# A change to a kernel

A Trainium2 kernel in raw Bass. Each change is traced through the code before it is run; then its result is given, and at the end why.

## The inputs

From the reference program:

~~~python
D_MODEL = 1024
BATCH = 1
SEQ = 256
DEPTH = 2
GRID_W = 64
CTX_LEN = 256
N_EVEN = (DEPTH + 1) // 2
N_ODD = DEPTH // 2
C_HYENA = D_MODEL // 2
C_NA = D_MODEL - C_HYENA
NA_HEAD_DIM = 32
NA_HEADS = C_NA // NA_HEAD_DIM
NA_WIN_R = 8
NA_WIN_C = 16
NA_QB = 16
NA_BAND = NA_QB + NA_WIN_C
HYENA_ORDER = 2
HYENA_SHORT = 3
HYENA_EMB = 33
HYENA_BANDS = (HYENA_EMB - 1) // 2
HYENA_FILTER_HID = 64
HYENA_FAST_DECAY = 0.3
HYENA_SLOW_DECAY = 1.5
HYENA_TARGET = 1e-2
F_GROUPS = 4
D_FF = 2816
N_EXPERTS = 8
TOP_K = 2
D_FF_EXPERT = 3584
N_MOD = 6
EPS = 1e-6
NEG_INF = -1e30
N_MIXERS = 2
N_RET = (DEPTH + 1) // 2
N_S5 = DEPTH // 2
RET_HEADS = 4
RET_DK = D_MODEL // RET_HEADS
RET_DV = 2 * RET_DK
RET_QK = RET_HEADS * RET_DK
RET_V = RET_HEADS * RET_DV
RET_PROJ = 2 * RET_QK + 2 * RET_V
RET_CHUNK = 128
ROPE_BASE = 10000.0
S5_GROUP = 16
S5_GROUPS = D_MODEL // S5_GROUP
S5_STATE = 64
DT_MIN = 1e-3
DT_MAX = 1e-1
CONV_W = 3
_drawn_inputs = setup_inputs
def setup_inputs(seed=0):
    out = dict(first_inputs(seed))
    for name, value in second_inputs(seed + 1).items():
        if name != "x":
            out[name + "_2"] = value
    return out
def setup_inputs(seed=0):
    import zlib
    import numpy as np
    out = dict(_drawn_inputs(seed))
    spreads = {}
    factors = {'hy_f_b1': 2.96,
     'hy_f_b2': 3.605,
     'na_rpb': 4.767,
     's5_lam_re_2': 64.0,
     's5_log_dt_2': 120.672,
     's5_b_re_2': 192.016,
     's5_b_im_2': 23.382,
     's5_c_re_2': 172.856,
     's5_c_im_2': 25.269,
     'ffn_conv_b_2': 5.171,
     'final_norm_g_2': 22.693,
     'hy_f_freq': 3.258,
     's5_lam_im_2': 5.511,
     'hy_short_b': 2.702,
     'b_router': 2.708}
    for name, (base, spread) in spreads.items():
        noise = np.random.default_rng([zlib.crc32(name.encode()), seed]).standard_normal(out[name].shape)
        drawn = base * np.exp(spread * noise) if base else spread * noise
        out[name] = __import__('jax').numpy.asarray(drawn.astype(out[name].dtype))
    for name, factor in factors.items():
        out[name] = (out[name] * factor).astype(out[name].dtype)
    return out
~~~

## The kernel

This version passes the check below. Parts that the changes do not touch are left out, as marked.

~~~python
import math
from contextlib import ExitStack
import numpy as np
import concourse.bass as bass
from concourse import mybir
F32 = mybir.dt.float32
F32R = mybir.dt.float32r
I32 = mybir.dt.int32
U32 = mybir.dt.uint32
ACT = mybir.ActivationFunctionType
ALU = mybir.AluOpType
AX = mybir.AxisListType
P = 128
D = 1024
KD = D // P
SEQ = 256
TT = SEQ // P
# ... lines 18 to 21 left out
CH = 512
# ... lines 23 to 26 left out
GRID_W = 64
GRID_R = SEQ // GRID_W
WIN_R, WIN_C = 8, 16
RPB_R, RPB_C = 2 * WIN_R - 1, 2 * WIN_C - 1
HEADS = 16
HEAD_DIM = 32
# ... lines 33 to 53 left out
    def step(self, ins, sem=None):
        sem = sem or self.own
        self.n[sem.name] = self.n.get(sem.name, 0) + 1
        ins.then_inc(sem, 1)
        return sem, self.n[sem.name]
    def link(self, ins, sem=None):
# ... lines 60 to 70 left out
        self.earlier, self.done_earlier = earlier, done_earlier
        self.first = {}
        for i, it in enumerate(items):
# ... lines 74 to 97 left out
def build(nc, A, out):
    with ExitStack() as ctx:
# ... lines 100 to 102 left out
        def sem(name):
            if name not in sems:
                sems[name] = ctx.enter_context(nc.semaphore(name))
            return sems[name]
# ... lines 107 to 158 left out
        ident = sb("ident", [P, P])
# ... lines 160 to 166 left out
        PS = [ctx.enter_context(nc.psum_tensor(f"bank{i}", [P, BANK], F32)) for i in range(8)]
# ... lines 168 to 180 left out
        def bank(i, a=None):
            return PS[i][:, :] if a is None else PS[i][:, :].rearrange("p (a b) -> p a b", a=a)
        def over(ap, n):
            return ap.unsqueeze(1).to_broadcast([ap.shape[0], n, ap.shape[1]])
        def along(ap, n):
            return ap.unsqueeze(2).to_broadcast([ap.shape[0], ap.shape[1], n])
        short_w = vec[:, 24:60].rearrange("p (t m) -> p t m", t=3)
        short_b = vec[:, 60:72]
        skip = vec[:, 72:80]
        lam_re, lam_im, log_dt, s5_d = vec[:, 80:112], vec[:, 112:144], vec[:, 144:176], vec[:, 176:184]
        conv_w = [vec[:, 184 + 66 * l:250 + 66 * l].rearrange("p (t m) -> p t m", t=3) for l in range(2)]
        conv_b = [vec[:, 316 + 22 * l:338 + 22 * l] for l in range(2)]
        ss, std, rinv = small[:, 126:130], small[:, 2:4], small[:, 4:6]
        csil = small[:, 6:30]
        sk_rn = small[:, 30:38]
        rsum, rsum_inv = small[:, 38:70], small[:, 70:102]
        mx = small[:, 102:104]
        bn6 = small[:, 104:116].rearrange("p (t s) -> p t s", t=2)
        bn2 = small[:, 116:120].rearrange("p (t s) -> p t s", t=2)
        gstd, grstd = small[:, 120:122], small[:, 122:124]
        std_ctx, rinv_ctx = small[:, 130:132], small[:, 132:134]
        pick_row = small[:, 134:136]
        def ada_part(i):
            return AD[:, D * i:D * (i + 1)]
        ZC = at(0, HY_CHUNKS, SEQ)
        ACX = at(0, D)
        GX = at(2 * D, D)
        QT = at(3072, 4, SEQ)
        KT = at(4096, 4, SEQ)
        KCT = at(5120, 4, SEQ)
        V = at(6144, TT, CH)
        VC = at(7168, TT, CH)
        FW3 = at(3072, 4 * CH, parts=HY_HID)
        FEATS = at(5120, SEQ, parts=HY_EMB)
        FW1 = at(5376, HY_HID, parts=HY_EMB)
        FW2 = at(5440, HY_HID, parts=HY_HID)
        FV = at(5504, 4, parts=HY_HID)
        FA = [at(5632 + 256 * i, SEQ, parts=HY_HID) for i in range(5)]
        YT = at(8192, KD, SEQ)
        CX = at(8192, TT, D)
        HCT = at(8192, KD, SEQ)
        KS = at(10240, 2, 4, CH)
        ABS = AD[:, 2 * D:6 * D].rearrange("p (o t d n) -> p o t d n", o=2, t=TT, d=2)
        DFTF = at(14336, TT, 2 * SEQ)
        IDFT = at(15360, 4, SEQ)
        FH = at(16384, TT, 4, CH)
        DFTB = at(20480, TT, 2 * SEQ)
        DEC = at(21504, TT, CH)
        BIA = [at(off, 4, GRID_R, GRID_W) for off in (16384, 17408, 18432, 19456, 13312, 14336, 15360, 20480)]
        WIN = at(21568, GRID_W)
        NS = [at(10240 + 512 * i, 512) for i in range(2)]
        NP = [at(11264 + 512 * i, 512) for i in range(2)]
# ... lines 233 to 238 stand in the diff
        HYT = [at(20544 + 512 * i, CH) for i in range(2)]
        XT_MIX = at(18496, BANK)
        NFT = at(21632, CH)
        eps = small[:, 124:125]
        HID = at(0, FF_CHUNKS, SEQ)
        SIL = [at(5632 + 512 * i, 2, SEQ) for i in range(2)]
        XT = at(6656, BANK)
        GC = [at(7168 + 512 * i, 2, SEQ) for i in range(2)]
        SPREADS = [(0, 0), "ctx", (0, 1), (0, 2), (1, 0), (1, 1), (1, 2), (2, 0), (2, 1), (2, 2), (3, 0), (3, 1), (3, 2)]
        BY_ACT = ((2, 0), (3, 1), (3, 2))
        def spread_at(which):
            return SPREADS.index(which) + 1
        def mod_evacs(which):
            n = spread_at(which)
            alone = sum(w in BY_ACT for w in SPREADS[:n])
            return 2 * n + 2 * alone, 2 * (n - alone)
        def mod_row(a, g):
            return MODR[:, g, :] if a < 3 else G[:, BANK * (g % 2):BANK * (g % 2) + BANK]
        FOD = at(8192, TT, 2 * SEQ)
        FOL = at(9216, 2, TT, SEQ)
        FAB = at(10240, TT, 4, 2 * SEQ)
        FYT = at(14336, KD, SEQ)
        def bcast(row):
            return row.partition_broadcast(P)
        NORM = {n: i for i, n in enumerate(["hy", "ctx", "ffn", "four", "moe", "fin0", "ret", "cf0", "s5", "cf1", "fin1"])}
        TURN = {n: i for i, n in enumerate(["hy", "ctx", "ffn", "four", "moe", "ret", "cf0", "s5", "cf1"])}
        GB_LOADS = {n: i for i, n in enumerate(["hy", "ctx", "ffn", "four", "moe", "fin0", "fin1"])}
        RET_TILES = 2 * RET_HEADS
        HID_FFN, HID_CF = 0, [FF // 256, 2 * (FF // 256)]
        GAIN_USES = {"ffn": 2, "four": 3, "moe": 4, "fin0": 5, "fin1": 9}
        def parts(name, at_byte, off, *shape):
            return nc.alloc_sbuf_tensor_at(name, [P, *shape], F32R, offset=at_byte + 4 * off)
        E8 = EXPERTS
        NARROW, WIDE, EXTRA = 64, P, 32
        FULL = WIDE + EXTRA
        MAX_ROUNDS = E8 + SEQ * 2 // (FULL + 1)
        COLS = MAX_ROUNDS + 1
        NEXT = 2 * COLS
        CAND = 2 * E8
        SPLIT = 4
        HALF = TILE // 2
        WH = [parts(f"w_high{i}", arena_at, HALF * i, HALF) for i in range(SPLIT)]
        WL = [parts(f"w_low{i}", arena_at, HALF * (SPLIT + i), HALF) for i in range(SPLIT)]
        MHTH = [parts(f"hidden_high{i}", arena_at, 8192 + 512 * i, 4, P) for i in range(2)]
        MHTL = [parts(f"hidden_low{i}", arena_at, 9216 + 512 * i, 4, P) for i in range(2)]
        MHTN = [at(10240 + 256 * i, 2, P) for i in range(2)]
        MHTX = [at(10752 + P * i, P) for i in range(2)]
        XGF = at(11008, KD, NARROW)
        XGX = at(11520, KD, EXTRA)
        XGH = parts("tokens_high", ad_at, 0, KD, P)
        XGL = parts("tokens_low", ad_at, D, KD, P)
# ... lines 290 to 386 left out
        def moe_tensor(pe, mod_rows):
# ... lines 388 to 398 left out
            pe.wait_ge(sem("modr_ready"), 7)
            pe.matmul(PS[4][:, 0:1], ident[:, :], ones[:, 0:1], start=True, stop=True).then_inc(sem("w_used"), USED_FREE)
            pe.matmul(PS[4][:, 1:2], ident[:, :], ones[:, 0:1], start=True, stop=True).then_inc(sem("tile_used"), RING)
# ... lines 402 to 407 left out
            def turn_gates():
                for i, pg in enumerate((PGW, PGN)):
                    for t in range(TT):
                        mm = pe.transpose(PS[3][:, SEQ * i + P * t:SEQ * i + P * t + P], pg[:, t, :], ident[:, :])
# ... lines 412 to 415 left out
            pe.wait_ge(sem("modr_ready"), 8)
# ... lines 417 to 419 left out
            def narrow(g):
                pe.wait_ge(sem("xg_low"), g + 1)
                for c in range(MOE_STEPS):
# ... lines 423 to 438 left out
                    if 1 <= c <= MOE_CHUNKS:
# ... lines 440 to 444 left out
                        for b in range(2):
                            o = SEQ * ((c - 1) % 2) + P * b
                            mm = pe.transpose(PS[7][:, o:o + P], MS[(c - 1) % 2][:, P * b:P * b + P], ident[:, :])
# ... lines 448 to 479 left out
            def wide(g, j):
# ... lines 481 to 519 left out
                for t in range(TT):
                    mm = pe.transpose(PS[3][:, SEQ + P * t:SEQ + P * t + P], PGX[:, t, :], ident[:, :])
                mm.then_inc(sem("extra_gathered"), 1)
                pe.wait_ge(sem("extra_x"), j + 1)
                for c in range(MOE_STEPS):
# ... lines 525 to 532 left out
                    if 1 <= c <= MOE_CHUNKS:
# ... lines 534 to 538 left out
                        pe.transpose(PS[3][:, P:2 * P], MSX[(c - 1) % 2], ident[:, :])
                        for q in range(4):
                            mm = pe.transpose(PS[7][:, P * q:P * q + P], MS[(c - 1) % 2][:, P * q:P * q + P], ident[:, :])
# ... lines 542 to 571 left out
            pe.matmul(PS[2][:, 0:1], ident[:, :], ones[:, 0:1], start=True, stop=True).then_inc(sem("moe_done"), 1)
            pe.wait_ge(sem("moe_added"), 1)
        def moe_scalar(act, ch):
# ... lines 575 to 577 left out
            def tokens_high():
                for i in range(2):
                    act.activation(XGF[:, 4 * i:4 * i + 4, :], bank(i, 4)[:, :, 0:NARROW], ACT.Copy)
                for i in range(2):
                    ins = act.activation(XGH[:, 4 * i:4 * i + 4, :], bank(i, 4), ACT.Copy)
# ... lines 583 to 595 left out
            def narrow(g):
                now, after = experts_of(g)
                i = 0
                for c in range(MOE_STEPS):
# ... lines 600 to 611 left out
                    if 1 <= c <= MOE_CHUNKS:
# ... lines 613 to 616 left out
                        act.activation(MHTN[(c - 1) % 2], PS[7][:, o:o + SEQ].rearrange("p (b n) -> p b n", b=2), ACT.Copy)\
# ... lines 618 to 621 left out
            def wide(g, j):
                now, after = experts_of(g)
                def split(kind, c, first=0, last=4):
                    for q in range(first, last):
# ... lines 626 to 631 left out
                        act.activation(WH[half % SPLIT][:, :], slot(moe_first + i)[:, HALF * (half % 2):HALF * (half % 2) + HALF], ACT.Copy)\
# ... lines 633 to 642 left out
                def hidden_high(c):
                    if 1 <= c <= MOE_CHUNKS:
# ... lines 645 to 648 left out
                        act.activation(MHTX[(c - 1) % 2], PS[3][:, P:2 * P], ACT.Copy)
                        act.activation(MHTH[(c - 1) % 2][:, :, :], bank(7, 4), ACT.Copy).then_inc(sem("hid_high"), 1)
                act.wait_ge(sem("extra_gathered"), 2 * j + 1)
                act.activation(XGX, PS[1][:, 0:SEQ].rearrange("p (k n) -> p k n", k=KD), ACT.Copy).then_inc(sem("extra_x"), 1)
# ... lines 653 to 674 left out
            act.activation(GT1[:, 0, :], M8[:, 0, :], ACT.Copy).then_inc(sem("ring_free"), 1)
# ... lines 676 to 885 left out
        def s5_step(i):
            t, pair = divmod(i, S5_PAIRS)
            return t, pair // 2, pair % 2, 2 * pair
# ... lines 889 to 933 left out
        def ret_turn_evac(act, ch, h):
            for t in range(TT):
                act.wait_ge(sem("ret_turned"), 2 * h + t + 1)
                ch.step(act.activation(OTT[:, 4 * h:4 * h + 4, P * t:P * t + P], bank(4 + t, 4), ACT.Copy), sem("ott_ready"))
# ... lines 938 to 947 left out
        def s5_vector(dve, ch, tt, ts, stt, to_period, gain_of, scale_shift, turn_evac, mod_ready, mod_here):
            link = ch.link
            mag, ar, ai, nr, den, fr, fi, t0, t1 = (SP[:, i, :] for i in range(3, 12))
            gain_of("s5", "scale", ada_part(1))
# ... lines 952 to 985 left out
            stt(CFI, CTMP[0], -1.0, CFI, ALU.mult, ALU.subtract, sem("s5_c"))
            tt(CFR, CFR, CTMP[1], ALU.subtract, sem("s5_c"))
            ts(NCFR, CFR, -1.0, None, ALU.mult, s=sem("s5_c"))
            def skip_term(g):
# ... lines 990 to 993 left out
                stt(SU, UT[:, q, P * t:P * t + P], s5_d[:, q:q + 1], PS[2 + g % 2][:, 0:P], ALU.mult, ALU.add, sem("s5_du"))
# ... lines 995 to 1034 left out
            gain_of("cf1", "scale", ada_part(4))
# ... lines 1036 to 1072 left out
        def _(pool):
# ... lines 1074 to 1077 left out
            pool.dma_start(ident[:, :], A["t_ident"]).then_inc(sem("ident_landed"), 16)
# ... lines 1079 to 1092 left out
            def bias_load(gi):
                t, h0 = gi // 4, 4 * (gi % 4)
                for rr in range(2):
                    for h in range(4):
                        off = ((h0 + h) * RPB_R + WIN_R - 1 - (2 * t + rr)) * RPB_C + WIN_C - GRID_W
                        src = bass.AP(A["na_rpb"].tensor, off, [[1, GRID_W], [RPB_C, GRID_R], [1, GRID_W]])
# ... lines 1099 to 1127 left out
        def _(pe):
            def turn(name, b=0):
                i = TURN[name]
                for t in range(TT):
                    pe.wait_ge(sem("norm_h"), 2 * i + t + 1)
                    for half in range(2):
                        for q in range(4):
                            k = 4 * half + q
                            mm = pe.transpose(PS[b + 2 * t + half][:, P * q:P * q + P], H[:, t, P * k:P * k + P], ident[:, :])
# ... lines 1137 to 1149 left out
            def mod_spread(a, g, which, b=0):
                pe.wait_ge(sem("modr_ready"), 3 * a + g + 1)
# ... lines 1152 to 1282 left out
            pe.wait_ge(sem("abs_sum"), 2)
            pe.wait_ge(sem("pool_filled"), 3)
            turned("ctx")
            for o in range(2):
                for c in range(4):
                    mm = pe.matmul(PS[6][:, 4 * o + c:4 * o + c + 1], ABS[:, o, 0, 0, P * c:P * c + P], ones[:, 0:1], start=True, stop=True)
            mm.then_inc(sem("filter_out"), 1)
            base = sa.first["q_in"]
            for j in range(2):
                sa.need(pe, base + j)
                columns(sa, base + j, 4 + j, HT).then_inc(sa.done, 1)
            base = sa.first["k_in"]
            for j in range(2):
                if j:
                    pe.wait_ge(sem("zc_ready"), 6)
                else:
                    pe.wait_ge(sem("filter_ready"), 12)
                sa.need(pe, base + j)
                columns(sa, base + j, 6 if j == 0 else 0, HT)
                columns(sa, base + j, 7 if j == 0 else 1, HCT).then_inc(sa.done, 1)
            base = sa.first["v_in"]
            pe.wait_ge(sem("qkv_ready"), 2)
            for h in range(2):
                sa.need(pe, base + h)
                w = cols_of(base + h, 4)
                for s in range(4):
                    src = HT if s < 2 else HCT
                    for k in range(4):
                        mm = pe.matmul(bank(2 + s), src[:, 4 * h + k, P * (s % 2):P * (s % 2) + P], w[:, k, :],
                                       start=h + k == 0, stop=h == 1 and k == 3)
                mm.then_inc(sa.done, 1)
            pe.wait_ge(sem("idft_landed"), 16)
            for o in range(2):
                if o == 0:
                    pe.wait_ge(sem("zc_ready"), 6)
                    pe.wait_ge(sem("qkv_ready"), 10)
                else:
                    pe.wait_ge(sem("hy_out"), 4)
                for t in range(TT):
                    for c in range(4):
                        mm = pe.transpose(PS[t][:, P * c:P * c + P], ZC[:, c, P * t:P * t + P], ident[:, :])
                    mm.then_inc(sem("hy_turned"), 1)
                pe.wait_ge(sem("hy_vt"), 2 * (o + 1))
                for i in range(4):
                    for t in range(TT):
                        mm = pe.matmul(bank(2 + i), DFTF[:, t, P * i:P * i + P], VT[:, t, :], start=t == 0, stop=t == 1)
                mm.then_inc(sem("hy_spec"), 1)
                mod_rows(sa, 0, 1 + o, 0, KD, 1)
                pe.wait_ge(sem("hy_prod"), o + 1)
                for c in range(4):
                    for i in range(4):
                        mm = pe.matmul(PS[6 + c // 2][:, SEQ * (c % 2):SEQ * (c % 2) + SEQ], YF[:, i, P * c:P * c + P], IDFT[:, i, :],
# ... lines 1335 to 1348 stand in the diff
                for kc in range(4):
                    v = V if kc < 2 else VC
                    mm = pe.matmul(PS[4 + t][32 * (h % 4):32 * (h % 4) + 32, P * (h // 4):P * (h // 4) + P],
                                   v[:, kc % 2, 32 * h:32 * h + 32], NPT[it % 2][:, kc, :], start=kc == 0, stop=kc == 3)
                mm.then_inc(sem("na_out"), 1)
# ... lines 1354 to 1366 stand in the diff
                for kc in range(4):
                    mm = pe.transpose(PS[2 + it % 2][:, P * kc:P * kc + P], NP[it % 2][:, P * kc:P * kc + P], ident[:, :])
# ... lines 1369 to 1376 stand in the diff
            pe.wait_ge(sem("yt_na"), 2)
            def second_spread(j):
                if j == 2:
                    mod_taken((0, 1))
                    mod_spread(0, 2, 0)
            def rows_behind(st, a, g, addition):
                pe.wait_ge(sem("x_part"), 3 * addition + 1)
                mod_rows(st, a, g, 0, KD, 4)
            rows_out(sa, "mix", lambda k: YT[:, k, :], 4, second_spread)
            rows_behind(sa, 1, 0, 0)
            mod_taken((0, 2))
            turn("ffn")
            turned("ffn")
            gated_ffn(sa, "ffn_up", "ffn_down", HID_FFN, lambda: mod_spread(1, 0, 0, 4))
            rows_behind(sa, 1, 1, 1)
            turn("four")
            turned("four")
            pe.wait_ge(sem("four_landed"), 32)
            for t in range(TT):
                for g in range(4):
                    b = 4 * t + g
                    if b == 4:
                        pe.wait_ge(sem("modr_ready"), 5)
                    for k in range(2):
                        mm = pe.matmul(bank(b), HT[:, 2 * g + k, P * t:P * t + P], FOD[:, k, :], start=k == 0, stop=k == 1)
                    mm.then_inc(sem("four_feat"), 1)
            pe.wait_ge(sem("four_ab_act"), 3)
            mod_rows(sa, 1, 2, 0, KD, 4)
            pe.wait_ge(sem("four_ab_act"), 4)
            pe.wait_ge(sem("four_ab_dve"), 4)
            for f in range(KD):
                if f == 2:
                    pe.wait_ge(sem("modr_ready"), 6)
                    mod_spread(1, 1, 0, 4)
                if f == 6:
                    mod_taken((1, 1))
                    mod_spread(1, 2, 0, 4)
                g, half = f // 2, f % 2
                for s in range(4):
                    t, im = s % 2, s // 2
                    mm = pe.matmul(PS[f // 2][:, SEQ * half:SEQ * half + SEQ],
                                   FAB[:, t, g, SEQ * im + P * half:SEQ * im + P * half + P], FOL[:, im, t, :],
                                   start=s == 0, stop=s == 3)
                if half:
                    mm.then_inc(sem("four_feat"), 1)
            mod_taken((1, 2))
            rows_out(sa, "four", lambda k: FYT[:, k, :], 4, lambda j: pe.wait_ge(sem("four_ab_act"), j + 5))
            rows_behind(sa, 2, 0, 2)
            turn("moe")
            turned("moe")
            moe_tensor(pe, mod_rows)
            mod_spread(2, 0, 1)
            mod_taken((2, 0))
            turn("ret")
            turned("ret")
# ... lines 1432 to 1471 left out
            def ret_turn(h):
                pe.wait_ge(sem("ret_gated"), 2 * (h + 1))
                for t in range(TT):
                    if h >= 1:
                        pe.wait_ge(sem("ott_ready"), 2 * (h - 1) + t + 1)
                    elif t == 1:
                        pe.wait_ge(sem("modr_ready"), 9)
                    for q in range(4):
                        mm = pe.transpose(PS[4 + t][:, P * q:P * q + P], SG[:, t, h, P * q:P * q + P], ident[:, :])
# ... lines 1481 to 1581 left out
        def _(act):
            ch = Chain(act, sem("act_chain"))
            def input_stats(x, landed, scratch, deviation):
                act.wait_ge(sem(landed), 16)
                for t in range(TT):
                    ch.link(act.activation(scratch[:, t, :], x[:, t, :], ACT.Square, accum_out=ss[:, t:t + 1]))
                    ch.step(act.activation(deviation[:, t:t + 1], ss[:, t:t + 1], ACT.Sqrt, scale=1.0 / D, bias=eps), sem("norm_std"))
            def mod_evac(which, first, b=0):
                act.wait_ge(sem("mod_spread"), spread_at(which))
                for j in range(4 if which in BY_ACT else 2):
                    ch.step(act.activation(first[:, BANK * j:BANK * (j + 1)], bank(b + j), ACT.Copy), sem("mod_act"))
            def norm_stats(x, count=None, addition=None):
                ch.step(act.activation(ss[:, 2:3], eps, ACT.Sqrt))
                for t in range(TT):
# ... lines 1596 to 1600 left out
                    ch.step(act.activation(std[:, t:t + 1], ss[:, t:t + 1], ACT.Sqrt, scale=1.0 / D, bias=eps), sem("norm_std"))
            def turn_evac(name, dst, b=0):
                i = TURN[name]
                for t in range(TT):
                    act.wait_ge(sem("norm_turned"), 4 * i + 2 * t + 1)
                    ch.step(act.activation(dst[:, 0:4, P * t:P * t + P], bank(b + 2 * t, 4), ACT.Copy), sem("ht_act"))
            def tokens_high(part):
                for side in ("ht_act", "ht_dve"):
                    act.wait_ge(sem(side), 2 * (TURN[TURN_OF[part]] + 1))
                for h in range(2):
                    act.activation(HT_HIGH[part][:, 4 * h:4 * h + 4, :], HT[:, 4 * h:4 * h + 4, :], ACT.Copy).then_inc(sem("ht_high"), 1)
            def weights_high(st, part, halves, room):
                base = st.first[part]
                for n, tile, q in halves:
# ... lines 1615 to 1618 left out
                    act.activation(high_of(part, n), slot(base + tile)[:, HALF * q:HALF * q + HALF], ACT.Copy).then_inc(sem("up_high"), 1)
            def gated_ffn(st, up, hid_base, conv=None, spread=None):
                def hidden_high(j):
                    act.wait_ge(sem("hid_taken"), hid_base + j + 1)
                    act.activation(HID_HIGH[:, 2 * j:2 * j + 2, :], SIL[j % 2], ACT.Copy).then_inc(sem("hid_top"), 1)
                base = st.first[up]
                for j in range(FF // 256):
# ... lines 1626 to 1645 left out
                    else:
                        for m in range(2):
                            ch.step(act.activation(GC[j % 2][:, m, :], PS[b][:, SEQ * m:SEQ * m + SEQ], ACT.Identity,
                                                   scale=conv_w[conv][:, 2, 2 * j + m:2 * j + m + 1],
# ... lines 1650 to 1659 left out
            rows = A["b_ada"][0:1, :].rearrange("o (g j n) -> o g j n", g=ADA_GROUPS, j=4)
            for j in range(4):
                for r in range(2):
                    act.dma_start(MODR[32 * j + r:32 * j + r + 1, :, :], rows[:, :, j, :]).then_inc(sem("bias_landed"), 16)
            act.wait_ge(sem("front_ready"), 1)
            act.wait_ge(sem("vec_landed"), 16)
            ch.step(act.activation(csil, vec[:, 0:24], ACT.Silu), sem("c_silu"))
            for l in range(2):
                act.wait_ge(sem("filter_ready"), l + 1)
                ch.step(act.activation(FA[3 + l], FA[2], ACT.Sin), sem("filter_sin"))
            input_stats(X, "x_landed", H, std)
            act.wait_ge(sem("filter_ready"), 11)
            for o in range(2):
                fo = FH.rearrange("p t o n -> p t (o n)")[:, :, 2 * CH * o:2 * CH * (o + 1)]
                ch.step(act.activation(ABS[:, o].rearrange("p t d n -> p t (d n)"), fo, ACT.Abs), sem("filter_sin"))
            for i in range(4):
                act.wait_ge(sem("ks_done"), i + 1)
                ch.step(act.activation(KS[:, 0, i, :], bank(4 + i), ACT.Copy), sem("ks_ready"))
            input_stats(CX, "ctx_landed", HT[:, :, :].rearrange("p a b -> p (a b)").rearrange("p (t d) -> p t d", t=TT), std_ctx)
            mod_evac((0, 0), ada_part(0))
            mod_evac("ctx", ACX)
            turn_evac("hy", HT)
            for i in range(4, 8):
                act.wait_ge(sem("ks_done"), i + 1)
                ch.step(act.activation(KS[:, 1, i % 4, :], bank(i), ACT.Copy), sem("ks_ready"))
            turn_evac("ctx", HCT, 4)
            base = sa.first["hy_in"]
            for j in range(6):
                sa.wait_done(act, base + j)
                if j == 0:
                    act.wait_ge(sem("norm_h"), 4)
                for m in range(2):
                    c = 2 * j + m
                    ch.step(act.activation(ZC[:, c, :], PS[j % 4][:, SEQ * m:SEQ * m + SEQ], ACT.Identity,
                                           scale=short_w[:, 1, c:c + 1], bias=short_b[:, c:c + 1]), sem("zc_tap"))
            base = sa.first["q_in"]
            for j in range(2):
                sa.wait_done(act, base + j)
                for m in range(2):
                    src = PS[4 + j][:, SEQ * m:SEQ * m + SEQ].rearrange("p (r c) -> p r c", c=GRID_W)
                    dst = QT[:, 2 * j + m, :].rearrange("p (r c) -> p r c", c=GRID_W)[:, :, ::-1]
                    ins = act.activation(dst, src, ACT.Copy)
                ch.step(ins, sem("qkv_ready"))
            base = sa.first["k_in"]
            for j in range(2):
                sa.wait_done(act, base + j)
                for s, dst in enumerate((KT, KCT)):
                    ch.step(act.activation(dst[:, 2 * j:2 * j + 2, :], bank((6 if j == 0 else 0) + s, 2), ACT.Copy), sem("qkv_ready"))
            sa.wait_done(act, sa.first["v_in"] + 1)
            for s in range(4):
                ch.step(act.activation((V if s < 2 else VC)[:, s % 2, :], bank(2 + s), ACT.Copy), sem("qkv_ready"))
            for o in range(2):
# ... lines 1712 to 1739 stand in the diff
            turn_evac("ffn", HT)
            gated_ffn(sa, "ffn_up", HID_FFN, spread=(1, 0))
            norm_stats(X, 2, 1)
            turn_evac("four", HT)
            for i in range(0, 8, 2):
                act.wait_ge(sem("four_feat"), i + 1)
                ch.step(act.activation(FAB[:, i // 4, i % 4, :], bank(i), ACT.Copy), sem("four_ab_act"))
            for f in range(4):
                if f in (1, 3):
                    mod_evac((1, 1 + f // 2), ada_part(2 + 2 * (f // 2)), 4)
                act.wait_ge(sem("four_feat"), f + 9)
                ch.step(act.activation(FYT[:, 2 * f:2 * f + 2, :], bank(f, 2), ACT.Copy), sem("four_ab_act"))
            norm_stats(X, 3, 2)
            turn_evac("moe", HT)
            moe_scalar(act, ch)
            act.wait_ge(sem("moe_added"), 1)
            norm_stats(X)
            mod_evac((2, 0), AD[:, 0:2 * D])
            norm_stats(X, 4)
            turn_evac("ret", HT)
            tokens_high("ret_qk")
            weights_high(sbm, "ret_qk", ret_halves(2, 4), 4)
            act.wait_ge(sem("ret_arg"), 1)
            ch.step(act.activation(RSIN, RANG[2], ACT.Sin), sem("ret_table"))
            act.wait_ge(sem("ret_arg"), 2)
            ch.step(act.activation(RCOS, RANG[3], ACT.Sin), sem("ret_table"))
            weights_high(sbm, "ret_qk", ret_halves(4, 5), 4)
            mod_evac((2, 1), ada_part(2), 4)
            weights_high(sbm, "ret_qk", ret_halves(5, RET_TILES + 1), 4)
            base = sbm.first["ret_vg"]
            for n in range(8):
                weights_high(sbm, "ret_qk", ret_halves(RET_TILES + 2 * n + 1, min(RET_TILES + 2 * n + 3, RET_TILES + 16)), 4)
                sbm.wait_done(act, base + 2 * n + 1)
                for t in range(TT):
                    dst = (RV if n < 4 else SG)[:, t, n % 4, :]
                    ch.step(act.activation(dst, bank(2 + 2 * (n % 2) + t), ACT.Copy if n < 4 else ACT.Silu), sem("vg_ready"))
            for h in range(RET_HEADS):
                act.wait_ge(sem("ret_var"), h + 1)
                ch.step(act.activation(gstd, bn2[:, :, 1], ACT.Sqrt, bias=eps), sem("ret_std"))
                if h >= 1:
                    ret_turn_evac(act, ch, h - 1)
            ret_turn_evac(act, ch, RET_HEADS - 1)
            mod_evac((2, 2), ada_part(4))
            norm_stats(X, 5, 3)
            turn_evac("cf0", HT)
            gated_ffn(sbm, "cf_up0", HID_CF[0], 0, (3, 0))
            ch.step(act.activation(SP[:, 0, :], log_dt, ACT.Exp), sem("s5_dt"))
            act.wait_ge(sem("s5_arg"), 1)
            ch.step(act.activation(SP[:, 3, :], SP[:, 2, :], ACT.Exp), sem("s5_trig"))
            ch.step(act.activation(EK[:, 1], EA[:, 2], ACT.Sin), sem("s5_trig"))
            ch.step(act.activation(EK[:, 0], EA[:, 3], ACT.Sin), sem("s5_trig"))
# ... lines 1791 to 1793 left out
            for j in range(4):
                sbm.wait_done(act, base + j)
                ch.step(act.activation(UT[:, 2 * j:2 * j + 2, :], bank(4 + j, 2), ACT.Copy), sem("s5_u"))
# ... lines 1797 to 1817 left out
        def _(dve):
# ... lines 1819 to 1827 left out
            def stt(out, a, sc, b, op0, op1, s=None):
                link(dve.scalar_tensor_tensor(out=out, in0=a, scalar=sc, in1=b, op0=op0, op1=op1), s)
            def to_period(dst, x, tmp, quarter, s):
# ... lines 1831 to 1833 left out
                stt(dst, tmp, -PI_A, x, ALU.mult, ALU.add)
                stt(dst, tmp, -PI_B, dst, ALU.mult, ALU.add)
                stt(dst, tmp, -PI_C, dst, ALU.mult, ALU.add)
# ... lines 1837 to 1839 left out
            def gain_of(name, gain, scale):
                if gain == "load":
                    dve.wait_ge(sem("gain_landed"), 16 * (GB_LOADS[name] + 1))
                    stt(G[:, :], scale, 1.0, G[:, :], ALU.add, ALU.mult)
                else:
                    ts(G[:, :], scale, 1.0, None, ALU.add)
# ... lines 1846 to 1848 left out
            def scale_shift(name, x, shift, gain=G[:, :], dev=std, inv=rinv):
                for t in range(TT):
# ... lines 1851 to 1853 left out
                    stt(H[:, t, :], x[:, t, :], inv[:, t:t + 1], gain, ALU.mult, ALU.mult, sem("gain_used") if t == TT - 1 else None)
# ... lines 1855 to 1860 left out
            def mod_ready(st, a, g, b):
                st.wait_done(dve, st.first[f"ada{a}_{g}"] + KD - 1)
                dve.wait_ge(*((sem("mod_bias"), (192, 384, 448 if g == 0 else 576)[a - 1]) if a else (sem("bias_landed"), 128)))
                tt(mod_row(a, g), mod_row(a, g), bank(b), ALU.add, sem("modr_ready"))
# ... lines 1865 to 1870 left out
            def mod_gain(g, gain):
                dve.wait_ge(sem("mod_spread"), g + 1)
                for j in range(2):
                    c = slice(BANK * j, BANK * (j + 1))
                    stt(gain[:, c], bank(2 + j), 1.0, gain[:, c], ALU.add, ALU.mult, sem("mod_dve"))
# ... lines 1876 to 1898 left out
            def gated_ffn(st, up, hid_base, conv=None, spread=None):
# ... lines 1900 to 1905 left out
                for j in range(FF // 256):
# ... lines 1907 to 1920 left out
                    if conv is not None:
                        k = (FF // 256) * conv + j
                        dve.wait_ge(sem("conv_tap"), 2 * k + 2)
                        for m in range(2):
                            c = 2 * j + m
                            g, o = GC[j % 2][:, m, :], SEQ * m
                            stt(g[:, 2:SEQ], PS[b][:, o:o + SEQ - 2], conv_w[conv][:, 0, c:c + 1], g[:, 2:SEQ], ALU.mult, ALU.add)
                            stt(g[:, 1:SEQ], PS[b][:, o:o + SEQ - 1], conv_w[conv][:, 1, c:c + 1], g[:, 1:SEQ], ALU.mult, ALU.add,
# ... lines 1929 to 1944 left out
            def pick_rows(i, r):
                link(dve.tensor_reduce(pick_row[:, i:i + 1], ident[:, :].rearrange("p (q r) -> p r q", r=32)[:, r, :], AX.X, ALU.add))
# ... lines 1947 to 1973 left out
            scale_shift("ctx", CX, ACX, GX, std_ctx, rinv_ctx)
            turn_evac("ctx", HCT, 4)
            pick_rows(1, 2)
            base = sa.first["hy_in"]
            for j in range(6):
                dve.wait_ge(sem("zc_tap"), 2 * j + 2)
                for m in range(2):
                    c, o = 2 * j + m, SEQ * m
                    stt(ZC[:, c, 1:SEQ], PS[j % 4][:, o:o + SEQ - 1], short_w[:, 0, c:c + 1], ZC[:, c, 1:SEQ], ALU.mult, ALU.add)
                    stt(ZC[:, c, 0:SEQ - 1], PS[j % 4][:, o + 1:o + SEQ], short_w[:, 2, c:c + 1], ZC[:, c, 0:SEQ - 1], ALU.mult, ALU.add,
                        sem("zc_ready") if m else None)
            dve.wait_ge(sem("filter_out"), 11)
            ts(sk_rn, PS[6][:, 0:8], EPS, None, ALU.add, s=sem("filter_ready"))
            link(dve.reciprocal(sk_rn, sk_rn))
            T4 = HYT
            for o in range(2):
                dve.wait_ge(sem("hy_spec"), o + 1)
                if o:
                    dve.wait_ge(sem("hy_conv"), 4)
                for f in range(2):
                    ur, ui, kr, ki = bank(2 + f), bank(4 + f), KS[:, o, f, :], KS[:, o, 2 + f, :]
                    tt(YF[:, f, :], ur, kr, ALU.mult)
                    tt(T4[0], ui, ki, ALU.mult)
                    tt(YF[:, 2 + f, :], ur, ki, ALU.mult)
                    tt(T4[1], ui, kr, ALU.mult)
                    tt(YF[:, f, :], YF[:, f, :], T4[0], ALU.subtract)
                    tt(YF[:, 2 + f, :], YF[:, 2 + f, :], T4[1], ALU.add)
                tt(YF[0:1, 0, :], PS[2][0:1, :], KS[0:1, o, 0, :], ALU.mult)
                tt(YF[0:1, 2, :], PS[4][0:1, :], KS[0:1, o, 2, :], ALU.mult, sem("hy_prod"))
                mod_ready(sa, 0, 1 + o, 1)
                for c in range(4):
                    dve.wait_ge(sem("hy_conv"), 4 * o + 2 * (c // 2) + 2)
                    y = PS[6 + c // 2][:, SEQ * (c % 2):SEQ * (c % 2) + SEQ]
                    tmp = T4[c % 2][:, 0:SEQ]
                    ts(tmp, y, sk_rn[:, 4 * o + c:4 * o + c + 1], None, ALU.mult)
                    stt(tmp, ZC[:, c, :], skip[:, 4 * o + c:4 * o + c + 1], tmp, ALU.mult, ALU.add)
                    tt((YT if o else ZC)[:, c, :], ZC[:, 4 * (o + 1) + c, :], tmp, ALU.mult, sem("hy_out"))
            def row_factors(t):
                dve.wait_ge(sem("na_exp"), HEADS * (t + 1))
                link(dve.reciprocal(rsum_inv[:, HEADS * t:HEADS * t + HEADS], rsum[:, HEADS * t:HEADS * t + HEADS]))
                if t:
                    dve.wait_ge(sem("na_o_turned"), t)
                link(dve.tensor_copy(NFT.rearrange("p (h d) -> p h d", d=HEAD_DIM),
                                     along(rsum_inv[:, HEADS * t:HEADS * t + HEADS], HEAD_DIM)), sem("na_norm"))
            def head_outputs(t):
                dve.wait_ge(sem("na_out"), HEADS * (t + 1))
                dve.wait_ge(sem("na_factor"), t + 1)
                tt(YT[:, 4:8, P * t:P * t + P], bank(4 + t, 4), NF[:, t], ALU.mult, sem("yt_na"))
            for it in range(TT * HEADS):
                gi = it // 4
                dve.wait_ge(sem("na_scores"), it + 1)
# ... lines 2025 to 2039 stand in the diff
            mod_here((0, 2))
            gain_of("ffn", "load", ada_part(4))
            add_to_x(0, sa, sa.first["mix"] + 3, ada_part(2), XT_MIX)
            scale_shift("ffn", X, ada_part(3))
            turn_evac("ffn", HT)
            gated_ffn(sa, "ffn_up", HID_FFN, spread=(1, 0))
            mod_here((1, 0))
            add_to_x(1, sa, sa.first["ffn_down"] + FF // 256 - 1, ada_part(5), XT)
            gain_of("four", "load", ada_part(1))
            scale_shift("four", X, ada_part(0))
            turn_evac("four", HT)
            mod_ready(sa, 1, 1, 4)
            for i in range(1, 8, 2):
                dve.wait_ge(sem("four_feat"), i + 1)
                link(dve.tensor_copy(FAB[:, i // 4, i % 4, :], bank(i)), sem("four_ab_dve"))
            mod_ready(sa, 1, 2, 4)
            mod_evac((1, 1), ada_part(3), 4)
            mod_evac((1, 2), ada_part(5), 4)
            mod_here((1, 2))
            gain_of("moe", "load", ada_part(4))
            add_to_x(2, sa, sa.first["four"] + 3, ada_part(2), XT)
            scale_shift("moe", X, ada_part(3))
            turn_evac("moe", HT)
            mod_ready(sa, 2, 0, 4)
            moe_vector(dve, ch, mod_ready)
            dve.wait_ge(sem("gain_landed"), 16 * (GB_LOADS["fin0"] + 1))
            for t in range(TT):
                inverse_rms("fin0", t)
                stt(X[:, t, :], X[:, t, :], rinv[:, t:t + 1], G[:, :], ALU.mult, ALU.mult, sem("x_ready") if t else None)
            mod_here((2, 0))
            gain_of("ret", "scale", ada_part(1))
            scale_shift("ret", X, ada_part(0))
            turn_evac("ret", HT)
            dve.wait_ge(sem("ret_landed"), 48)
            link(dve.tensor_copy(RANG[0], RPOS))
            ts(RANG[0], RANG[0], INVF, None, ALU.mult)
            to_period(RANG[2], RANG[0], RANG[1], 0, sem("ret_arg"))
            to_period(RANG[3], RANG[0], RANG[1], 1, sem("ret_arg"))
            tokens_low("ret_qk")
            weights_low(sbm, "ret_qk", ret_halves(2, 4))
            dve.wait_ge(sem("ret_table"), 2)
            base = sbm.first["ret_qk"]
            for j in range(RET_TILES):
                dst = (QR if j < 4 else KR)[:, 2 * (j % 4):2 * (j % 4) + 2, :]
                if j == 3:
                    mod_evac((2, 1), ada_part(3), 4)
                sbm.wait_done(dve, base + j)
                tt(RM[0], bank(j % 2, 2), over(RCOS, 2), ALU.mult)
                tt(RM[1], bank(j % 2, 2), over(RSIN, 2), ALU.mult, sem("rot_done"))
                tt(dst[:, 0, :], RM[0][:, 0, :], RM[1][:, 1, :], ALU.subtract)
                tt(dst[:, 1, :], RM[1][:, 0, :], RM[0][:, 1, :], ALU.add, sem("rot_out"))
# ... lines 2091 to 2116 left out
            gain_of("cf0", "scale", ada_part(4))
# ... lines 2118 to 2124 left out
            s5_vector(dve, ch, tt, ts, stt, to_period, gain_of, scale_shift, turn_evac, mod_ready, mod_here)
# ... lines 2126 to 2130 left out
            for t in range(TT):
                inverse_rms("fin1", t)
                stt(H[:, t, :], X[:, t, :], rinv[:, t:t + 1], G[:, :], ALU.mult, ALU.mult, sem("out_ready") if t else None)
def shape_tables():
# ... lines 2135 to 2159 left out
    start = np.clip(q - WIN_C // 2, 0, GRID_W - WIN_C)[:, None]
    key = np.arange(GRID_W)[None, :]
# ... lines 2162 to 2225 left out
~~~

## The check

Each version is built for the chip and then run in the instruction-level simulator with its race detector on. The run must end, and the outputs must be finite and agree with the reference within bounds. A version can fail by a data race, a semaphore race, a deadlock, NaN or inf, wrong values, a read of memory that it has not written, or a refusal by the build. The simulator fills memory that was never written with NaN and refuses most reads of bytes that still belong to an earlier tile. The race detector takes semaphore waits and drains, with what follows from them, as order. Queue order serves between TensorE's matmuls and transposes, except in the row-tile case below; on another engine it does not order a compute instruction's write after an earlier compute instruction's read, whatever the distance. It also counts as data races, when nothing orders them, two engines on one PSUM bank and 32-partition quadrant, reads included; two matmuls from different row tiles of one tiling mode into one bank and quadrant; and two Pool instructions in which different Q7 cores both read or both write the same 16 partitions, the cores being counted from each operand's start partition. A wait on an engine's compute instruction covers its earlier compute instructions. Most reads of SBUF or PSUM bytes last written under another tensor's name are refused, padding included.

## Change 1, to the kernel above

~~~diff
--- before.py
+++ after.py
@@ -233,6 +233,8 @@
         NPT = [at(12288 + 512 * i, 4, P) for i in range(2)]
         VT = H[:, 0, :].rearrange("p (t n) -> p t n", t=TT)
         NF = H[:, 1, :].rearrange("p (t k n) -> p t k n", t=TT, k=4)
+        def score_bank(it):
+            return PS[(0, 1, 6, 7)[it % 4]]
         def backwards(ap):
             return ap.rearrange("p k (r c) -> p (k r) c", c=GRID_W)[:, :, ::-1]
         YF = HT[:, :, :].rearrange("p a b -> p (a b)").rearrange("p (i n) -> p i n", i=4)
@@ -1335,14 +1337,17 @@
                                        start=i == 0, stop=i == 3)
                     mm.then_inc(sem("hy_conv"), 1)
             NA = TT * HEADS
-            def scores(it):
-                t, h = it // HEADS, it % HEADS
-                r, c = 32 * (h % 4), h // 4
-                if it >= 2:
-                    pe.wait_ge(sem("na_max"), it - 1)
-                pe.matmul(PS[it % 2][:, 0:SEQ], QT[r:r + 32, c, P * t:P * t + P], KT[r:r + 32, c, :], start=True, stop=True)
-                pe.matmul(PS[it % 2][:, SEQ:2 * SEQ], QT[r:r + 32, c, P * t:P * t + P], KCT[r:r + 32, c, :], start=True, stop=True)\
-                    .then_inc(sem("na_scores"), 1)
+            def scores(pair):
+                heads = (2 * pair, 2 * pair + 1)
+                if pair >= 2:
+                    pe.wait_ge(sem("na_max"), 2 * pair - 2)
+                for o, keys in ((0, KT), (SEQ, KCT)):
+                    for it in heads:
+                        t, h = it // HEADS, it % HEADS
+                        r, c = 32 * (h % 4), h // 4
+                        mm = pe.matmul(score_bank(it)[:, o:o + SEQ], QT[r:r + 32, c, P * t:P * t + P], keys[r:r + 32, c, :], start=True, stop=True)
+                        if o:
+                            mm.then_inc(sem("na_scores"), 1)
             def weigh(it):
                 t, h = it // HEADS, it % HEADS
                 pe.wait_ge(sem("na_pt"), it + 1)
@@ -1354,13 +1359,14 @@
             def row_factors(t):
                 pe.wait_ge(sem("na_norm"), t + 1)
                 for k in range(4):
-                    mm = pe.matmul(PS[6 + t][:, P * k:P * k + P], NFT[:, P * k:P * k + P], ident[:, :], start=True, stop=True)
+                    mm = pe.matmul(PS[t][:, P * k:P * k + P], NFT[:, P * k:P * k + P], ident[:, :], start=True, stop=True)
                 mm.then_inc(sem("na_o_turned"), 1)
+            pe.wait_ge(sem("modr_ready"), 3)
             scores(0)
             pe.wait_ge(sem("hy_out"), 8)
             for it in range(NA):
-                if it + 1 < NA:
-                    scores(it + 1)
+                if it % 2 == 0 and it + 2 < NA:
+                    scores(it // 2 + 1)
                 pe.wait_ge(sem("na_exp"), it + 1)
                 if it >= 2:
                     pe.wait_ge(sem("na_pt"), it - 1)
@@ -1369,8 +1375,8 @@
                 mm.then_inc(sem("na_turned"), 1)
                 if it >= 1:
                     weigh(it - 1)
-                if it in (HEADS + 2, NA - 1):
-                    row_factors(it // (NA - 1))
+                if it >= NA - 2:
+                    row_factors(it - NA + 2)
             weigh(NA - 1)
             mod_spread(0, 1, 0)
             pe.wait_ge(sem("na_factor"), 2)
@@ -1712,28 +1718,24 @@
                 for t in range(TT):
                     act.wait_ge(sem("hy_turned"), 2 * o + t + 1)
                     ch.step(act.activation(VT[:, t, :], bank(t), ACT.Copy), sem("hy_vt"))
-            def context_scores(it):
-                act.wait_ge(sem("na_scores"), it + 1)
-                if it >= 2:
-                    act.wait_ge(sem("na_exp"), it - 1)
-                ch.step(act.activation(NS[it % 2][:, SEQ:2 * SEQ], PS[it % 2][:, SEQ:2 * SEQ], ACT.Copy, scale=HEAD_DIM ** -0.5), sem("na_ctx"))
-            context_scores(0)
-            for it in range(TT * HEADS):
+            def probabilities(it):
                 act.wait_ge(sem("na_max"), it + 1)
                 if it >= 2:
                     act.wait_ge(sem("na_turned"), it - 1)
                 ch.step(act.activation(NP[it % 2], NS[it % 2], ACT.Exp, bias=mx[:, it % 2:it % 2 + 1],
                                        accum_out=rsum[:, it:it + 1]), sem("na_exp"))
+            probabilities(0)
+            for it in range(TT * HEADS):
                 if it + 1 < TT * HEADS:
-                    context_scores(it + 1)
+                    probabilities(it + 1)
                 act.wait_ge(sem("na_turned"), it + 1)
                 if it >= 2:
                     act.wait_ge(sem("na_out"), it - 1)
                 ch.step(act.activation(backwards(NPT[it % 2]), PS[2 + it % 2][:, :].rearrange("p (r c) -> p r c", c=GRID_W), ACT.Copy), sem("na_pt"))
-                if it in (HEADS + 2, TT * HEADS - 1):
-                    t = it // (TT * HEADS - 1)
+                if it >= TT * HEADS - 2:
+                    t = it - (TT * HEADS - 2)
                     act.wait_ge(sem("na_o_turned"), t + 1)
-                    ch.step(act.activation(backwards(NF[:, t]), PS[6 + t][:, :].rearrange("p (r c) -> p r c", c=GRID_W), ACT.Copy), sem("na_factor"))
+                    ch.step(act.activation(backwards(NF[:, t]), PS[t][:, :].rearrange("p (r c) -> p r c", c=GRID_W), ACT.Copy), sem("na_factor"))
             mod_evac((0, 1), ada_part(2))
             mod_evac((0, 2), ada_part(4))
             norm_stats(X, 1, 0)
@@ -2025,15 +2027,14 @@
                 dve.wait_ge(sem("rpb_ready"), gi + 1)
                 if it >= 2:
                     dve.wait_ge(sem("na_exp"), it - 1)
-                dve.wait_ge(sem("na_ctx"), it + 1)
-                stt(NS[it % 2][:, 0:SEQ], PS[it % 2][:, 0:SEQ], HEAD_DIM ** -0.5,
+                dve.tensor_scalar(NS[it % 2][:, SEQ:2 * SEQ], score_bank(it)[:, SEQ:2 * SEQ], HEAD_DIM ** -0.5, None, ALU.mult)
+                stt(NS[it % 2][:, 0:SEQ], score_bank(it)[:, 0:SEQ], HEAD_DIM ** -0.5,
                     BIA[gi][:, it % 4].rearrange("p r k -> p (r k)"), ALU.mult, ALU.add)
                 link(dve.tensor_reduce(mx[:, it % 2:it % 2 + 1], NS[it % 2], AX.X, ALU.max, negate=True), sem("na_max"))
                 if it == HEADS + 1:
                     row_factors(0)
-                if it == HEADS + 4:
-                    head_outputs(0)
             row_factors(1)
+            head_outputs(0)
             head_outputs(1)
             mod_evac((0, 1), ada_part(3))
             mod_evac((0, 2), ada_part(5))
~~~

### Trace

1. Inventory, in diff order.
- New helper `score_bank(it)`: banks 0, 1, 6, 7 by `it % 4`.
- PE `scores` takes a pair of heads, interleaves KT and KCT matmuls, and waits `na_max >= 2*pair-2` from pair 2.
- PE `row_factors(t)` writes `PS[t]` instead of `PS[6 + t]`.
- PE gains `modr_ready >= 3` before `scores(0)`; pairs are issued at even `it`.
- PE `row_factors` moves to `it` = 30 and 31. `mod_spread(0, 1, 0)` and then the `na_factor` wait stay after `weigh(NA - 1)`.
- ACT loses `context_scores` and `na_ctx`, runs `probabilities` one head ahead, and reads `PS[t]` into NF at 30 and 31.
- DVE gains an unlinked `tensor_scalar` from the score bank into the upper half of NS, and drops its `na_ctx` wait. `head_outputs(0)` moves after `row_factors(1)`.

2. Can a pair overwrite unread scores? Pair 2 (heads 4, 5) reuses banks 0 and 1 of heads 0 and 1 and waits `na_max >= 2`. Pair 8 (heads 16, 17) waits 14, covering heads 12 and 13. Pair 15 (heads 30, 31; banks 6, 7) waits 28, covering heads 26 and 27. Each DVE reduce follows that head's PSUM reads, so the count is exact.

3. Do different row tiles meet in one bank? The row start is `32 * (h % 4)`, and `h % 4` equals `it % 4` because HEADS is 16. Bank 0 therefore gets only row 0, bank 1 row 32, bank 6 row 64 and bank 7 row 96. Each matmul sets start and none accumulates, so clearing bits between the two halves loses no data.

4. Are the first banks free? Banks 0 and 1 held the `hy_turned` transposes, released by `hy_vt >= 4`. Bank 1 then held `mod_rows(sa, 0, 2, ...)`, read by DVE in `mod_ready(sa, 0, 2, 1)`, which is the third `modr_ready` increment. The new wait closes that. Banks 6 and 7 are first used by `scores(1)`, after `hy_out >= 8`, the last DVE read of the convolution. QT, KT and KCT are covered by `qkv_ready >= 10`.

5. Is the new DVE instruction ordered? It follows `na_scores >= it+1` and, from head 2, `na_exp >= it-1`, so ACT has finished with that NS slot. It has one PSUM input, an immediate and an fp32 SBUF output, all legal for VectorE. Its missing link is a question: the reduce reads its bytes. The following `stt` goes through `link`, whose body is left out; the same helper orders the old `stt` before the reduce, and a wait on `stt` covers the `tensor_scalar` before it. The two write disjoint halves of NS.

6. What did removing `na_ctx` take away? Its wait ordered ACT's upper-half write before the reduce. DVE now writes that half itself. ACT's exp waits `na_max >= it+1`. NP reuse: `probabilities(it)` waits `na_turned >= it-1`, which covers the transposes of head it-2. The first NP and NS bytes lie over KS, whose last readers are DVE products before `na_max`.

7. Does the loop stall?
- `it` = 0: PE issues pair 1 and waits `na_exp >= 1`, which needs only head 0.
- ACT at 0 runs `probabilities(1)`, needing `na_max >= 2`; head 1 came with pair 0.
- `it` = 16: PE issues pair 9, waiting `na_max >= 16`; DVE head 15 needs `na_exp >= 14`, already past.
- `it` = 30: PE turns head 30, runs `weigh(29)`, then `row_factors(0)` with `na_norm >= 1`, given at DVE head 17. ACT gives `na_pt` 31, then waits `na_o_turned >= 1`.
- `it` = 31: DVE's `row_factors(1)` needs `na_exp` 32 and `na_o_turned` 1, both supplied. PE's `row_factors(1)` gets `na_norm` 2. ACT gives `na_pt` 32 before waiting for `na_o_turned` 2.

No cycle appears.

8. Are banks 0 and 1 clear when `row_factors` writes them? At `it` = 30 PE has passed `na_exp >= 31`. That exp waited `na_max >= 31`, so the DVE reads of head 28 (bank 0) are over. At 31, `na_exp >= 32` covers head 29 (bank 1). NFT is rewritten only after `na_o_turned >= 1`.

9. Who frees banks 0 and 1 after `row_factors`? ACT reads `PS[t]` into NF and increments `na_factor`. On PE the tail is `weigh(NA - 1)`, `mod_spread(0, 1, 0)`, and only then `pe.wait_ge(sem("na_factor"), 2)`. The body of `mod_spread` is partly left out, but its output banks follow from the readers: ACT's `mod_evac((0, 1), ada_part(2))` takes `bank(b + j)` with b = 0 and j = 0, 1. So it writes banks 0 and 1. Its printed wait is `modr_ready >= 2`, long met.

10. Does another wait order that write after the NF read? The last relevant one is in `weigh(31)`: `na_pt >= 32`. ACT's order is copy 31 with `na_pt` 32, wait `na_o_turned >= 2`, then the read of `PS[1]` with `na_factor` 2. The read lies after the increment that PE waited for, so it is not covered. `PS[0]` is covered, since its read precedes `na_pt` 32. For `PS[1]` nothing printed orders ACT's read of all 128 partitions against PE's write of bank 1. With the old banks 6 and 7, the late wait was harmless. The Trainium skill's PSUM page says TensorE writing a bank and quadrant while ScalarE reads it is a collision, not arbitrated.

11. Remaining move: `head_outputs(0)` reads bank 4 after `na_out >= 16` and `na_factor >= 1`. Second-half heads write bank 5 and `mod_spread(0, 1, 0)` uses base 0, so bank 4 keeps its data. The row factors are values for the same heads as before, so no wrong arithmetic arises.

12. Weighing. The score loop, the semaphore counts and the new DVE operand hold. The one fault is bank 1: PE's spread of (0, 1) is not ordered after ACT's NF read of `PS[1]`, and the wait that would do it comes one line too late. The missing order exists on every schedule, so the race detector should report it. Only a wait in the unprinted part of `mod_spread` could cover it. The forecast is a data race.

Verdict before the run: it fails with a data race (chance of passing: 7 in 100).

### Result

The version failed with a data race.

~~~text
PsumBankConflict: PSUM bank conflict (core 0): Activation READ(bank1) and the earlier PE WRITE(bank1) both use PSUM bank 1, partitions 0-31, and nothing orders them: the earlier instruction is PE instruction #804 and engine Activation is only synchronized with PE instructions through #798.
Prior Instruction I-1953 :  PE Matmult out=[dt.float32@bank1_set:[[512, 128], [1, 512]]] in=[dt.float32@MODR_set+49664:[[1536, 32], [1, 512]], dt.float32@PICK0_set+4096:[[128, 32], [1, 128]]] start_tensor_calc=True stop_tensor_calc=True tile_size=(32, 128) tile_position=(32, 0) 
Current Instruction I-10279 : ACT Activation wait:S[na_o_turned]>=2 out=[dt.float32@H_set+1599:[[2048, 128], [64, 8], [-1, 64]]] in=[dt.float32@bank1_set:[[512, 128], [1, 512]], 0, 1, 0] func=ActivationFunctionType.Copy  update:S[na_factor]++1
~~~

## Trying a fix

Steps 9 and 10 found it: PE #804, the MODR matmul of `mod_spread(0, 1, 0)`, writes bank1 while ACT's I-10279, updating `na_factor`, is ordered only after PE #798. The spread must follow both NF reads, which the existing `na_factor` wait supplies if placed first.

~~~diff
--- before.py
+++ after.py
@@ -1379,6 +1379,6 @@
                     row_factors(it - NA + 2)
             weigh(NA - 1)
+            pe.wait_ge(sem("na_factor"), 2)
             mod_spread(0, 1, 0)
-            pe.wait_ge(sem("na_factor"), 2)
             pe.wait_ge(sem("yt_na"), 2)
             def second_spread(j):
~~~

`na_factor` reaches 2 only when ACT has read banks 0 and 1, so the spread's writes now follow. ACT needs only `na_o_turned` 2 and earlier PE work for that count, and nothing from the spread, so no cycle arises. Banks 2 and 3 are freed by `na_pt` 32. The remaining risk is a second fault later in the run, such as in the unprinted body of `link`, which seems small. Chance of passing: 91 in 100.

The patched version passed the check.

The run confirms that waiting for `na_factor` 2 before the spread removes the conflict and adds no deadlock; the patched version was not run on a chip. The patch cures the fault and gives up only the overlap of the spread with ACT's last factor copy. Writing the factors to `PS[6 + t]` again, free at heads 30 and 31, would be another place to mend, untested.

## Why change 1 failed

The deciding rule is from the check and the Trainium skill's PSUM page: two engines on one bank and quadrant need an order. `na_pt` 32 gives none, because ACT increments it before it reads bank 1. In the passing kernel the same tail was harmless because the factors lay in `PS[6 + t]`. The page says such an overlap raises `PSUM_COLLISION` and gives wrong reads, and a spread landing first would replace the factors, so a chip is at risk too (not run).

The trace in hindsight. Steps 9 and 10 decided it, and they hold. Step 9 inferred the spread's banks from `bank(b + j)` because the body is partly left out; the message confirms bank 1. Step 12 left open an unprinted wait inside `mod_spread`; the result rules out one that orders this pair. Step 5 rested on the unprinted body of `link`; the patched version, which keeps that `tensor_scalar`, passes the check.

To carry over. When a PSUM result moves to other banks, look up the next writer of the new banks and check that a wait before it, directly or through other engines, follows the completion of the last read. An increment that the reading engine gave before that read does not.
